# A change to a kernel

A Trainium2 kernel in raw Bass. Each change is traced through the code before it is run; then its result is given, and at the end why.

## The inputs

From the reference program:

~~~python
D_MODEL = 1024
BATCH = 1
SEQ = 512
DEPTH = 2
N_MEM = 256
N_MIXERS = 2
N_GLA = (DEPTH + 1) // 2
N_CONV = DEPTH // 2
GLA_HEADS = 4
GLA_DK = 128
GLA_DV = 256
GLA_QK = GLA_HEADS * GLA_DK
GLA_V = GLA_HEADS * GLA_DV
GLA_GATE_RANK = 16
GLA_GATE_NORM = 16.0
GLA_CHUNK = 64
CONV_CH = D_MODEL
CONV_WIDTH = 31
MEM_HEADS = 4
MEM_DH = 128
MEM_W = MEM_HEADS * MEM_DH
D_FF = 2816
ALPHA = (2 * DEPTH) ** 0.25
BETA = (8 * DEPTH) ** -0.25
LN_EPS = 1e-5
RMS_EPS = 1e-6
GLA_IN = 2 * GLA_QK + 2 * GLA_V + GLA_GATE_RANK + MEM_W
GLA_OUT_IN = GLA_V + MEM_W
CONV_IN = 2 * CONV_CH + MEM_W
CONV_OUT_IN = CONV_CH + MEM_W
kernel_name = "hybrid_gla_conformer_deepnorm_memory"
_drawn_inputs = setup_inputs
def setup_inputs(seed: int = 0) -> dict:
    key = jax.random.key(seed)
    ks = jax.random.split(key, 20)
    nrm = lambda k, shape, s: jax.random.normal(k, shape, jnp.float32) * s
    return {
        "x": nrm(ks[0], (BATCH, SEQ, D_MODEL), 1.0),
        "mem": nrm(ks[1], (BATCH, N_MEM, D_MODEL), 1.0),
        "ln_g": 1.0 + nrm(ks[2], (DEPTH, 3, D_MODEL), 0.01),
        "ln_b": nrm(ks[3], (DEPTH, 3, D_MODEL), 0.01),
        "ffn1_w_gu": nrm(ks[4], (DEPTH, D_MODEL, 2 * D_FF), D_MODEL ** -0.5),
        "ffn1_w_down": nrm(ks[5], (DEPTH, D_FF, D_MODEL), BETA * D_FF ** -0.5),
        "ffn2_w_gu": nrm(ks[6], (DEPTH, D_MODEL, 2 * D_FF), D_MODEL ** -0.5),
        "ffn2_w_down": nrm(ks[7], (DEPTH, D_FF, D_MODEL), BETA * D_FF ** -0.5),
        "mem_w_kv": nrm(ks[8], (DEPTH, D_MODEL, 2 * MEM_W), D_MODEL ** -0.5),
        "gla_w_in": nrm(ks[9], (N_GLA, D_MODEL, GLA_IN), D_MODEL ** -0.5),
        "gla_w_gate2": nrm(ks[10], (N_GLA, GLA_GATE_RANK, GLA_QK), GLA_GATE_RANK ** -0.5),
        "gla_b_gate": nrm(ks[11], (N_GLA, GLA_QK), 0.01),
        "gla_g_onorm": 1.0 + nrm(ks[12], (N_GLA, GLA_DV), 0.01),
        "gla_w_out": nrm(ks[13], (N_GLA, GLA_OUT_IN, D_MODEL), BETA * GLA_OUT_IN ** -0.5),
        "conv_w_in": nrm(ks[14], (N_CONV, D_MODEL, CONV_IN), D_MODEL ** -0.5),
        "conv_w_dw": nrm(ks[15], (N_CONV, CONV_WIDTH, CONV_CH), CONV_WIDTH ** -0.5),
        "conv_b_dw": nrm(ks[16], (N_CONV, CONV_CH), 0.01),
        "conv_ln_g": 1.0 + nrm(ks[17], (N_CONV, CONV_CH), 0.01),
        "conv_ln_b": nrm(ks[18], (N_CONV, CONV_CH), 0.01),
        "conv_w_out": nrm(ks[19], (N_CONV, CONV_OUT_IN, D_MODEL), BETA * CONV_OUT_IN ** -0.5),
    }
def setup_inputs(seed=0):
    import zlib
    import numpy as np
    out = dict(_drawn_inputs(seed))
    spreads = {}
    factors = {'gla_w_gate2': 3.108,
     'gla_b_gate': 24.252,
     'gla_g_onorm': 55.629,
     'conv_b_dw': 8.0,
     'conv_ln_g': 53.668,
     'conv_ln_b': 54.165,
     'mem': 3.328,
     'mem_w_kv': 3.24}
    for name, (base, spread) in spreads.items():
        noise = np.random.default_rng([zlib.crc32(name.encode()), seed]).standard_normal(out[name].shape)
        drawn = base * np.exp(spread * noise) if base else spread * noise
        out[name] = __import__('jax').numpy.asarray(drawn.astype(out[name].dtype))
    for name, factor in factors.items():
        out[name] = (out[name] * factor).astype(out[name].dtype)
    return out
~~~

## The kernel

This version passes the check below. Parts that the changes do not touch are left out, as marked.

~~~python
from contextlib import ExitStack
import concourse.bass as bass
from concourse import mybir
ALU = mybir.AluOpType
ACT = mybir.ActivationFunctionType
F32 = mybir.dt.float32
F32R = mybir.dt.float32r
I32 = mybir.dt.int32
AX_X = mybir.AxisListType.X
P = 128
SEQ = 512
D = 1024
DK = D // P
TB = SEQ // P
NMEM = 256
MB = NMEM // P
FF = 2816
FK = FF // P
HEADS = 4
DKH = 128
CHUNK = 64
NCH = SEQ // CHUNK
RANK = 16
WIDTH = 31
PAD = WIDTH - 1
DEPTH = 2
ALPHA = (2 * DEPTH) ** 0.25
LN_EPS = 1e-5
RMS_EPS = 1e-6
GATE_NORM = 16.0
MEM_SCALE = P ** -0.5
GLA_SCALE = DKH ** -0.5
OUT_K = 12
ALIGN = 112
ROW_G, ROW_B = 0, DEPTH * 3 * DK
ROW_BDW = 2 * ROW_B
ROW_CG, ROW_CB = ROW_BDW + DK, ROW_BDW + 2 * DK
ROW_GATE = ROW_BDW + 3 * DK
ROW_ONORM = ROW_GATE + HEADS
ROWS = ROW_ONORM + 2
KV_N = 0
N_FFN = FK + 16
FFN_N = [8, 70, 108, 168]
GLA_N, GLA_OUT_N = 46, 62
CONV_N, CONV_OUT_N = 146, 160
DIAG_N = CONV_N + 10
N_CHUNKS = 206
DOWN_K = [4, 4, 7, 7]
A_K, B_K = 4, 8
PE_C = 6
EARLY = 9
CONV_BLOCK = [0, 1, 2, 3, None, None, 6, 7, 4, 5]
TAP_BLOCK = [0, 2, 4]
GLU_BLOCK = [0, 1, 2, 3, 6, 7, 4, 5]
# ... lines 55 to 61 stand in the diff
SUMMED = FK - 2 * PLAIN
KEPT = 6
UP_BANKS = [(2, 3), (6, 7)]
LN_FFN = [0, 2, 3, 6]
LN_GLA_OUT, LN_CONV, LN_CONV_OUT = 1, 4, 5
LN_ROW = {0: 0, 1: 1, 2: 2, 3: 3, 5: 4, 6: 5}
HALVED = [6, 4, 6, 6, DK, 4, 6]
UNIT = [0, 2, 4, 6, 8, 9, 11]
HALF = SEQ // 2
def before(counts):
    return [sum(counts[:i]) for i in range(len(counts))]
Y_BASE = before(HALVED)
ACC_BASE = before([d - 1 for d in HALVED])
HALF_BASE = before([2 * (DK - d) for d in HALVED])
EVEN_BASE = before([6, 8, 6, 6, 0, 8, 6])
DOWN_BANKS = [(0, 1), (6, 7), (2, 3), ((0, 1), (6, 4))]
OUT_BANKS = [(0, 1), (2, 3), ((0, 1, 2, 3), (0, 1, 2, 3))]
FIN_BANK = [7, 6, 4, 7]
ROW_BANK = [(2, 3), (0, 1)]
LAST_ROWS = [(0, 0, 0, 4), (0, 1, 0, 4), (1, 0, 0, 4), (1, 1, 0, 2), (1, 1, 2, 2)]
def half_no(ln, h, d):
    return HALF_BASE[ln] + (DK - HALVED[ln]) * h + d - HALVED[ln]
def half_even(ln, h, d):
    first = HALVED[ln]
    return EVEN_BASE[ln] + first // 2 + (DK - first) * h + (d - first) // (1 + h) + 1
def x_base(ln, h=1):
    return DK * (UNIT[ln] + h + 1)
def tokens(ln, h):
    return slice(0, SEQ) if HALVED[ln] == DK else slice(HALF * h, HALF * h + HALF)
def blocks(ln, h):
    return range(TB) if HALVED[ln] == DK else range(2 * h, 2 * h + 2)
RES_BASE = [0, 16, 32, 48, 64, 64, 80]
RES_PER = 2
def gated_by(f, i):
    return PER_FFN * f + (2 * i if isinstance(i, int) and i < PLAIN else 4 * i - 2 * PLAIN)
def summed(f, i, g):
    return SUMMED * f - 2 * PLAIN + 2 * i + g
def build(nc, a, out):
    kv_dram = nc.dram_tensor("kv_scratch", (DEPTH, P, 2048), F32, kind="Internal").ap()
    diag_dram = nc.dram_tensor("diag_scratch", (len(TAPS_K), 2, P, 8, 2 * P), F32, kind="Internal").ap()
    lo_dram = nc.dram_tensor("lo_scratch", (EARLY, P, 8, 256), F32, kind="Internal").ap()
    with ExitStack() as ctx:
        def sem(name):
            return ctx.enter_context(nc.semaphore(name))
        def views(*specs):
            got = []
            with ExitStack() as part:
                for n, (name, shape, dt) in enumerate(specs):
                    got.append(part.enter_context(nc.sbuf_tensor(name, shape, dt)))
            return got
        def sb(name, shape, dt=F32):
            return ctx.enter_context(nc.sbuf_tensor(name, shape, dt))
        w_tap_hi = sb("w_tap_hi", [P, 2 * WIDTH], F32R)
        w_tap_lo = sb("w_tap_lo", [P, 2 * WIDTH], F32R)
        tiny = sb("tiny", [P, 72])
        prm = sb("prm", [P, ROWS])
        w_dw = sb("w_dw", [P, DK * WIDTH])
        ident = sb("ident", [P, P])
        ones = sb("ones", [P, P])
        small = sb("small", [P, 16])
        exp_last = sb("exp_last", [P, HEADS, NCH])
        align = sb("align", [P, ALIGN])
        xhi = sb("xhi", [P, DK, SEQ], F32R)
# ... lines 125 to 131 left out
        diag_tmp, = views(("diag_tmp", [P, 8, 2 * P], F32R))
# ... lines 133 to 202 left out
            sem(n) for n in ("rows_loaded", "first_loaded", "consts", "gate_w_loaded"))
        x_loaded = [sem("x_loaded0"), sem("x_loaded1")]
        mem_loaded = [sem("mem_loaded0"), sem("mem_loaded1")]
        raw_loaded = [sem("raw_loaded0"), sem("raw_loaded1")]
        hi_ready, lo_ready, w_used = sem("hi_ready"), sem("lo_ready"), sem("w_used")
        tr_done, tr_evac = sem("tr_done"), sem("tr_evac")
        mem_hi_ready, mem_ready = sem("mem_hi_ready"), sem("mem_ready")
        kv_evac, kv_stored, kv_loaded, first_hi, first_lo = (
            sem(n) for n in ("kv_evac", "kv_stored", "kv_loaded", "first_hi", "first_lo"))
        silu_done, mul_done, h_hi_done, h_done = (
            sem(n) for n in ("silu_done", "mul_done", "h_hi_done", "h_done"))
        y_even, y_evac, res_done, u0_ready, u_acc, q_acc, sq_done = (
            sem(n) for n in ("y_even", "y_evac", "res_done", "u0_ready", "u_acc", "q_acc", "sq_done"))
        shift_mm, shift_ready, stats_mm, stat_step, var_ready, rs_ready, rstd_diag, mean_mm, rstd_mm = (
            sem(n) for n in ("shift_mm", "shift_ready", "stats_mm", "stat_step", "var_ready",
                             "rs_ready", "rstd_diag", "mean_mm", "rstd_mm"))
        y_half, u_half, sq_half, q_half = (sem(n) for n in ("y_half", "u_half", "sq_half", "q_half"))
        centred, normed, affine_done, x_hi_ready, x_ready = (
            sem(n) for n in ("centred", "normed", "affine_done", "x_hi_ready", "x_ready"))
        gla_evac, z_mm, gate_act, gate_in, gate_chain, exps, prods = (
            sem(n) for n in ("gla_evac", "z_mm", "gate_act", "gate_in", "gate_chain",
                             "exps", "prods"))
        scores_mm, max_done, neg_max_done, p_exp, inv_done, p_norm, pt_mm, pt_evac, mo_mm, mo_hi_done, mo_done = (
            sem(n) for n in ("scores_mm", "max_done", "neg_max_done", "p_exp", "inv_done", "p_norm",
                             "pt_mm", "pt_evac", "mo_mm", "mo_hi_done", "mo_done"))
        kdt_mm, kdt_evac, att_mm, att_evac, ds_mm, state_done, o_mm, o_read, ss_done = (
            sem(n) for n in ("kdt_mm", "kdt_evac", "att_mm", "att_evac", "ds_mm", "state_done",
                             "o_mm", "o_read", "ss_done"))
        reset_done, att_clear, tap_init = sem("reset_done"), sem("att_clear"), sem("tap_init")
        rms_mm, rms_var, rms_rs, rms_diag, rms_bcast, y_scaled, y_ready, y_hi_done, y_done, gla_masks = (
            sem(n) for n in ("rms_mm", "rms_var", "rms_rs", "rms_diag", "rms_bcast", "y_scaled",
                             "y_ready", "y_hi_done", "y_done", "gla_masks"))
        diag_built, diag_stored = sem("diag_built"), sem("diag_stored")
        diag_loaded = [sem("diag_loaded0"), sem("diag_loaded1")]
        early_loaded, early_hi_done, early_done, early_stored = (
            sem(n) for n in ("early_loaded", "early_hi_done", "early_done", "early_stored"))
        conv_lo_loaded = [sem("conv_lo_loaded0"), sem("conv_lo_loaded1")]
        w_sum, ex_hi_ready, ex_lo_ready, part_mm, part_done, t_sum, t_hi_ready, t_ready = (
            sem(n) for n in ("w_sum", "ex_hi_ready", "ex_lo_ready", "part_mm", "part_done", "t_sum", "t_hi_ready", "t_ready"))
        conv_evac, glu_done, taps_done, conv_pad, tap_split, cin_hi_done, cin_done = (
            sem(n) for n in ("conv_evac", "glu_done", "taps_done", "conv_pad", "tap_split",
                             "cin_hi_done", "cin_done"))
        fin_mm, fin_act, fin_dve, out_stored = (sem(n) for n in ("fin_mm", "fin_act", "fin_dve", "out_stored"))
        gain_loaded, fin_rows, rows_centred, b_hi_done = (
            sem(n) for n in ("gain_loaded", "fin_rows", "rows_centred", "b_hi_done"))
        second_loaded, second_hi, second_lo = (sem(n) for n in ("second_loaded", "second_hi", "second_lo"))
        third_hi, third_lo, fin_pool = sem("third_hi"), sem("third_lo"), sem("fin_pool")
        block = ctx.enter_context(nc.Block())
        @block.sync
        def _(sp):
            def load(n, s, src, free=None):
                if not isinstance(n, int) or n >= 2:
                    if free is None:
                        sp.wait_ge(lo_ready, n - 1)
                    else:
                        sp.wait_ge(hi_ready, free)
                sp.dma_start(raw[:, s, 0:src.shape[1], 0:src.shape[2]], src).then_inc(raw_loaded[s], 16)
            def cols(w, c0, width=256):
                return w[:, :, bass.ds(c0, width)]
            def ffn(f):
                layer, which = divmod(f, 2)
                w_gu = a["ffn1_w_gu" if which == 0 else "ffn2_w_gu"][layer].rearrange("(k p) n -> p k n", p=P)
                w_dn = a["ffn1_w_down" if which == 0 else "ffn2_w_down"][layer].rearrange("(k p) n -> p k n", p=P)
# ... lines 266 to 272 stand in the diff
                        if i in (1, 2):
                            diagonal_store(2 * i - 2)
# ... lines 275 to 282 stand in the diff
                        load(n0 + 2 * i + 1, 1, cols(w_gu, i * 256 + FF))
                    def early_load(e):
                        sp.dma_start(early_raw[:, :, :], cols(w_conv[:, 4 * (f - 1):4 * f, :], e * 256 + 256)).then_inc(early_loaded, 16)
                    def early_store(e):
                        to = lo_dram[bass.ds(e, 1), :, 4 * (f - 1):4 * f, :].rearrange("e p k n -> p (e k) n")
# ... lines 288 to 296 stand in the diff
                            gate_and_up(i)
                            sp.wait_ge(early_done, EARLY * (f - 1) + i - 1)
                            early_store(i - 3)
                            early_load(i - 2)
                    else:
                        with sp.Fori(0, FK // 2) as i:
                            gate_and_up(i)
                n0 += FK
                def down_loads(p, cs):
                    for c in cs:
                        k, kc = sum(DOWN_K[:c]), DOWN_K[c]
                        load(n0 + 4 * p + c, c % 2, cols(w_dn[:, k:k + kc, :], p * 256))
                down_loads(0, (0, 1))
                if f in (1, 2):
# ... lines 311 to 320 stand in the diff
                kc = TAPS_K[g]
                sp.wait_ge(w_used, DIAG_N + g - 1)
                for half, to in enumerate((whi, wlo)):
                    sp.dma_start(to[:, g % 2, 0:kc, :].bitcast(F32), diag_dram[g, half, :, 0:kc, :]).then_inc(diag_loaded[g % 2], 16)
            def out_proj(w, n0, free=None):
                w = w.rearrange("(k p) n -> p k n", p=P)
                wa, wb = w[:, B_K:B_K + A_K, :], w[:, 0:B_K, :]
                load(n0, 0, cols(wa, 0), free)
                load(n0 + 1, 1, cols(wa, 256), free)
                if free is not None:
                    diagonals(2)
                    diagonals(3)
                load(n0 + 2, 0, cols(wb, 0))
                load(n0 + 3, 1, cols(wb, 256))
                load(n0 + 4, 0, cols(wa, 512))
                load(n0 + 5, 1, cols(wa, 768))
                load(n0 + 6, 0, cols(wb, 512))
                load(n0 + 7, 1, cols(wb, 768))
            def load_parameters():
                r0 = 0
                for name, rows in (("ln_g", DEPTH * 3 * DK), ("ln_b", DEPTH * 3 * DK), ("conv_b_dw", DK),
                                   ("conv_ln_g", DK), ("conv_ln_b", DK), ("gla_b_gate", HEADS), ("gla_g_onorm", 2)):
                    src = a[name]
                    src = (src.rearrange("l w (k p) -> (l w k) p", p=P) if len(src.shape) == 3
                           else src.rearrange("l (k p) -> (l k) p", p=P))
                    sp.dma_start(rows_in[r0:r0 + rows, :], src).then_inc(rows_loaded, 16)
                    r0 += rows
                sp.dma_start(dw_in[:, :], a["conv_w_dw"][0]).then_inc(rows_loaded, 16)
            mem = a["mem"][0].rearrange("(b p) d -> p b d", p=P)
            w0 = a["mem_w_kv"][0].rearrange("(k p) n -> p k n", p=P)
            for i in range(2):
                half = slice(4 * i, 4 * i + 4)
                sp.dma_start(mem_in[:, :, i * 512:(i + 1) * 512], mem[:, :, i * 512:(i + 1) * 512]).then_inc(mem_loaded[i], 16)
                sp.dma_start(raw[:, 0, half, :], w0[:, half, 0:256]).then_inc(raw_loaded[0] if i else first_loaded, 16)
            x_rows = a["x"][0].rearrange("(b p) d -> p b d", p=P)
            sp.dma_start(raw[:, 1, 0:4, :], w0[:, 0:4, 256:512]).then_inc(second_loaded, 16)
            sp.dma_start(raw[:, 1, 4:8, :], w0[:, 4:8, 256:512]).then_inc(raw_loaded[1], 16)
            for n in range(2, 8):
                w = a["mem_w_kv"][n // 4].rearrange("(k p) n -> p k n", p=P)
                load(KV_N + n, n % 2, cols(w, n % 4 * 256))
                if n in (5, 6):
                    i = n - 5
                    sp.dma_start(xin[:, :, i * 512:(i + 1) * 512], x_rows[:, :, i * 512:(i + 1) * 512]).then_inc(x_loaded[i], 16)
            load_parameters()
            ffn(0)
            w = a["gla_w_in"][0].rearrange("(k p) n -> p k n", p=P)
            n = GLA_N
            load(n, 0, cols(w, 3088))
            load(n + 1, 1, cols(w, 3344))
            load(n + 2, 0, cols(w[:, 0:4, :], 3072, RANK))
            load(n + 3, 1, cols(w[:, 4:8, :], 3072, RANK))
            sp.wait_ge(x_ready, x_base(LN_FFN[0]) + DK)
            sp.wait_ge(kv_stored, 64)
            sp.dma_start(kv_of[0], kv_dram[0]).then_inc(kv_loaded, 16)
            with sp.Fori(0, 6) as i:
                load(n + 4 + 2 * i, 0, cols(w, i * 512))
                load(n + 5 + 2 * i, 1, cols(w, i * 512 + 256))
            out_proj(a["gla_w_out"][0], GLA_OUT_N)
            ffn(1)
            ffn(2)
            w = a["conv_w_in"][0].rearrange("(k p) n -> p k n", p=P)
            n = CONV_N
            def conv_load(j, free=None):
                if CONV_BLOCK[j] is None:
                    load(n + j, j % 2, cols(w, 2 * D + 256 * (j - 4)), free)
# ... lines 386 to 391 left out
                for g in range(2):
                    sp.dma_start(raw[:, j % 2, :, g * P:(g + 1) * P],
                                 cols(w, g * D + c * P, P)).then_inc(raw_loaded[j % 2], 16)
# ... lines 395 to 408 left out
            sp.wait_ge(diag_stored, 16 * 2 * len(TAPS_K))
# ... lines 410 to 432 left out
        def _(pool):
# ... lines 434 to 437 left out
            def split_lo_blocks(n, s, kc=8, after_dve=False):
# ... lines 439 to 441 left out
                lo_blocks(wlo[:, s], raw[:, s], whi[:, s], range(kc)).then_inc(lo_ready, 1)
            def split_lo(n, s, kc=8, width=256, after_dve=False):
# ... lines 444 to 446 left out
                nc.gpsimd.tensor_tensor(wlo[:, s, 0:kc, 0:width], raw[:, s, 0:kc, 0:width],
                                        whi[:, s, 0:kc, 0:width].bitcast(F32), ALU.subtract).then_inc(lo_ready, 1)
# ... lines 449 to 453 left out
                    lo_blocks(to[:, 1, A_K * i:A_K * i + A_K, :], raw[:, i], to[:, 0, A_K * i:A_K * i + A_K, :],
                              range(A_K)).then_inc(lo_ready, 1)
            def lo_of(base, ks, tok, lo, hi):
                for k in ks:
                    pool.wait_ge(x_hi_ready, base + k + 1)
                    if base:
                        pool.wait_ge(affine_done, base - DK + k + 1)
                    nc.gpsimd.tensor_tensor(lo[:, k, tok], u[:, k, tok], hi[:, k, tok].bitcast(F32),
                                            ALU.subtract).then_inc(x_ready, 1)
            def rsqrt(ln, h):
                part = slice(blocks(ln, h)[0], blocks(ln, h)[-1] + 1)
                pool.wait_ge(var_ready, UNIT[ln] + h + 1)
                nc.gpsimd.tensor_tensor(rs[:, part], var[:, part], minus_half[:, part], ALU.pow).then_inc(rs_ready, 1)
            def norm(ln):
                rsqrt(ln, 0)
                lo_of(x_base(ln, 0), range(DK), tokens(ln, 0), xlo, xhi)
                rsqrt(ln, 1)
                lo_of(x_base(ln, 1), range(DK), tokens(ln, 1), xlo, xhi)
            def weight_sums(f, i, s):
                q = summed(f, i, s)
                pool.wait_ge(raw_loaded[s], 16 * (FFN_N[f] // 2 + (3 if f == 3 else 1) + i))
                if not isinstance(q, int) or q >= 2:
                    pool.wait_ge(ex_lo_ready, 2 * q - 2)
                w = raw[:, s, :, :]
                a11, a12, a21, a22 = w[:, 0:4, 0:P], w[:, 4:8, 0:P], w[:, 0:4, P:2 * P], w[:, 4:8, P:2 * P]
                nc.gpsimd.tensor_tensor(s12[s][:, 0], a21, a22, ALU.add).then_inc(w_sum, 1)
                pool.wait_ge(w_sum, 4 * q + 1)
                nc.gpsimd.tensor_tensor(s12[s][:, 1], s12[s][:, 0], a11, ALU.add).then_inc(w_sum, 1)
                nc.gpsimd.tensor_tensor(a21, a21, a11, ALU.add).then_inc(w_sum, 1)
                pool.wait_ge(w_sum, 4 * q + 2)
                if not isinstance(q, int) or q >= 1:
                    pool.wait_ge(ex_lo_ready, 2 * q - 1)
                nc.gpsimd.tensor_tensor(s4, a12, s12[s][:, 1], ALU.add).then_inc(w_sum, 1)
            def all_weight_sums(f):
                pool.wait_ge(t_ready, 4 * f + 4)
                with pool.Fori(PLAIN, FK // 2) as i:
                    weight_sums(f, i, 0)
                    weight_sums(f, i, 1)
            nc.gpsimd.memset(ones[:, :], 1.0).then_inc(consts, 1)
            nc.gpsimd.memset(ident[:, :], 0.0).then_inc(consts, 1)
            pool.wait_ge(consts, 2)
            nc.gpsimd.affine_select(out=ident[:, :], in_=ident[:, :], compare_op=ALU.not_equal, fill=1.0,
                                    base=0, pattern=[[-1, P]], channel_multiplier=1).then_inc(consts, 1)
            nc.gpsimd.memset(minus_half, -0.5).then_inc(consts, 1)
            lo_of(0, range(DK), slice(0, SEQ), xlo, xhi)
            pool.wait_ge(tap_split, 1)
            nc.gpsimd.tensor_tensor(w_tap_lo[:, :], w_dw[:, PE_C * WIDTH:(PE_C + 2) * WIDTH], w_tap_hi[:, :].bitcast(F32),
                                    ALU.subtract).then_inc(tap_split, 1)
            pool.wait_ge(tap_split, 2)
            def diagonal(i):
                g, kc = i // 2, TAPS_K[i // 2]
                if i:
                    pool.wait_ge(diag_stored, 16 * i)
                values = (w_tap_lo if i % 2 else w_tap_hi)[:, :].bitcast(F32).rearrange("p (t j) -> p j t", t=2)
                for t in range(2):
                    last = nc.gpsimd.tensor_tensor(
                        diag_tmp[:, 0:kc, t * P:(t + 1) * P],
                        ident[:, :].rearrange("p (a c) -> p a c", a=1).to_broadcast([P, kc, P]),
                        values[:, sum(TAPS_K[:g]):sum(TAPS_K[:g]) + kc, t:t + 1].to_broadcast([P, kc, P]), ALU.mult)
                last.then_inc(diag_built, 1)
            for d in range(3):
                diagonal(d)
            pool.wait_ge(t_ready, 4)
# ... lines 517 to 525 stand in the diff
            pool.wait_ge(gla_masks, 1)
            m = att_mask.rearrange("p (b i) -> p b i", b=TB)
            nc.gpsimd.affine_select(out=m, in_=m, compare_op=ALU.is_ge, fill=0.0, base=0,
                                    pattern=[[0, TB], [1, P]], channel_multiplier=-1).then_inc(gla_masks, 1)
            pool.wait_ge(gla_masks, 2)
            nc.gpsimd.memset(m[0:CHUNK, :, CHUNK:P], 0.0).then_inc(gla_masks, 1)
            for s in range(2):
                pool.wait_ge(hi_ready, GLA_N + 2 + s + 1)
                pool.wait_ge(lo_ready, GLA_N + 2 + s)
                nc.gpsimd.tensor_tensor(whi[:, s, 0:4, RANK:2 * RANK], raw[:, s, 0:4, 0:RANK],
                                        whi[:, s, 0:4, 0:RANK].bitcast(F32), ALU.subtract).then_inc(lo_ready, 1)
            split_lo(GLA_N + 5, 1, after_dve=True)
            with pool.Fori(1, 5) as i:
                split_lo(GLA_N + 4 + 2 * i, 0)
                split_lo(GLA_N + 5 + 2 * i, 1)
            split_lo_blocks(GLA_N + 14, 0)
            split_lo_blocks(GLA_N + 15, 1)
            pool.wait_ge(rms_var, 1)
            nc.gpsimd.tensor_tensor(rms_r, rms_v, minus_half, ALU.pow).then_inc(rms_rs, 1)
            split_lo_blocks(GLA_OUT_N, 0, A_K)
            split_lo_blocks(GLA_OUT_N + 1, 1, A_K)
            split_lo_blocks(GLA_OUT_N + 3, 1, B_K, after_dve=True)
# ... lines 548 to 553 stand in the diff
            norm(LN_FFN[2])
            nc.gpsimd.memset(conv_in[:, :, 0:PAD], 0.0).then_inc(conv_pad, 1)
            pool.wait_ge(hi_ready, CONV_OUT_N + 3)
            pool.wait_ge(lo_ready, CONV_OUT_N + 2)
            lo_blocks(wlo[:, 0], raw[:, 0], whi[:, 0], range(2))
            rsqrt(LN_CONV, 0)
            pool.wait_ge(rstd_diag, UNIT[LN_CONV] + 1)
            lo_blocks(wlo[:, 0], raw[:, 0], whi[:, 0], range(2, B_K)).then_inc(lo_ready, 1)
            pool.wait_ge(raw_loaded[1], 16 * (CONV_OUT_N // 2 + 4))
            pool.wait_ge(mo_mm, 2 * HEADS)
            nc.gpsimd.tensor_copy(b_hi_c[:, :, :], raw[:, 1, :, :]).then_inc(b_hi_done, 1)
            pool.wait_ge(b_hi_done, 1)
            pool.wait_ge(w_used, DIAG_N + len(TAPS_K))
            lo_blocks(b_lo_c, raw[:, 1], b_hi_c, range(8)).then_inc(lo_ready, 1)
            spare_lo_parts(LN_CONV_OUT, CONV_OUT_N)
            split_lo_blocks(CONV_OUT_N + 7, 1, B_K, after_dve=True)
            norm(LN_CONV_OUT)
            all_weight_sums(3)
            rsqrt(LN_FFN[3], 0)
            rsqrt(LN_FFN[3], 1)
            pool.wait_ge(rs_ready, UNIT[LN_FFN[3]] + 2)
            pool.wait_ge(gain_loaded, 64)
            pool.wait_ge(rows_centred, 1)
            rows = out_tok[:, 0:4, 2, :]
            nc.gpsimd.tensor_tensor(rows, rows, rs[:, 2:3].rearrange("p (a b) -> p a b", a=1).to_broadcast([P, 4, P]),
                                    ALU.mult).then_inc(fin_pool, 1)
            pool.wait_ge(fin_pool, 1)
            nc.gpsimd.tensor_tensor(rows, rows, offset[0].rearrange("p (k e) -> p k e", k=4), ALU.add).then_inc(fin_pool, 1)
        @block.scalar
        def _(act):
            def split_hi(turn, s, kc=8, width=256, late=False, used=None):
                n = 2 * turn + s
                if isinstance(n, int) and n >= N_CHUNKS:
                    return
                if not isinstance(n, int) or n >= 2:
                    act.wait_ge(w_used, n - 1 if used is None else used)
                loads = turn + 1 if not isinstance(turn, int) or n < DIAG_N else turn + 3
                if late:
                    loads = turn + 3
                elif isinstance(n, int) and CONV_N <= n < DIAG_N:
                    loads += sum(c is not None for c in CONV_BLOCK[s:n - CONV_N + 1:2])
                act.wait_ge(raw_loaded[s], 16 * loads)
                nc.scalar.copy(whi[:, s, 0:kc, 0:width], raw[:, s, 0:kc, 0:width]).then_inc(hi_ready, 1)
            def extra_hi(f, i, s):
                q = summed(f, i, s)
                act.wait_ge(w_sum, 4 * q + 4)
                nc.scalar.copy(ex_hi[s][:, 2], s4).then_inc(ex_hi_ready, 1)
                nc.scalar.copy(ex_hi[s][:, 0:2], s12[s][:, :, :, :]).then_inc(ex_hi_ready, 1)
            def next_hi(f, i, s):
                last = isinstance(i, int) and i == FK // 2 - 1
                if not isinstance(i, int) or PLAIN <= i + 1 < FK // 2:
                    act.wait_ge(w_sum, 4 * summed(f, i + 1, s) + 4)
                split_hi(FFN_N[f] // 2 + i + 1, s, DOWN_K[s] if last else 8, late=f == 3)
            def h_hi_parts(f, ks):
                for k in ks:
                    nc.scalar.copy(h_hi[:, k, :], hid[:, k, :]).then_inc(h_hi_done, 1)
            def ffn_pair(f, i):
                by_sums = not isinstance(i, int) or i >= PLAIN
                sums_next = not isinstance(i, int) or PLAIN <= i + 1 < FK // 2
                act.wait_ge(w_used, FFN_N[f] + 2 * i + 1)
                next_hi(f, i, 0)
                if not isinstance(i, int) or f + i > 0:
                    act.wait_ge(mul_done, gated_by(f, i))
# ... lines 617 to 823 left out
            def step(j, kc=8, width=256):
                act.wait_ge(w_used, GLA_N + j + 1)
                split_hi(t0 + (j + 2) // 2, j % 2, kc, width)
# ... lines 827 to 920 left out
            def conv_step(j, kc=8):
                act.wait_ge(w_used, CONV_N + j + 1)
                split_hi(t0 + (j + 2) // 2, j % 2, kc)
            def gated(j):
                n, b = GLU_EVAC.index(2 * (j + 1)), 2 * (j % 2)
# ... lines 926 to 958 left out
            act.sem_inc(hi_ready, len(TAPS_K))
# ... lines 960 to 996 left out
        def _(dve):
            def split_lo(n, s, kc=8, width=256):
# ... lines 999 to 1001 left out
                nc.vector.tensor_tensor(wlo[:, s, 0:kc, 0:width], raw[:, s, 0:kc, 0:width],
                                        whi[:, s, 0:kc, 0:width].bitcast(F32), ALU.subtract).then_inc(lo_ready, 1)
# ... lines 1004 to 1140 left out
                add_square(ln, 2 * p + 1, 1)
            def half_block(ln, h, d, n_used, coef, banks):
                tok, no = tokens(ln, h), half_no(ln, h, d)
                dve.wait_ge(res_done, RES_BASE[ln] + RES_PER * (d + 1))
                if h == 1 and d % 2:
                    dve.wait_ge(w_used, n_used - (DK - 1 - d) // 2)
                else:
                    dve.wait_ge(y_even, half_even(ln, h, d))
                nc.vector.scalar_tensor_tensor(out=u[:, d, tok], in0=bank[banks[h][d - HALVED[ln]]][:, tok], scalar=coef,
                                               in1=u[:, d, tok], op0=ALU.mult, op1=ALU.add).then_inc(y_half, 1)
                if d == HALVED[ln]:
                    dve.wait_ge(u_acc, ACC_BASE[ln] + HALVED[ln] - 1)
                else:
                    dve.wait_ge(u_half, no)
                dve.wait_ge(y_half, no + 1)
                nc.vector.tensor_tensor(usum[:, tok], usum[:, tok], u[:, d, tok], ALU.add).then_inc(u_half, 1)
            def half_square(ln, h, d):
                tok, no = tokens(ln, h), half_no(ln, h, d)
                if d == HALVED[ln]:
                    dve.wait_ge(q_acc, ACC_BASE[ln] + HALVED[ln] - 1)
                else:
                    dve.wait_ge(q_half, no)
                dve.wait_ge(sq_half, no + 1)
                nc.vector.tensor_tensor(qsum[:, tok], qsum[:, tok], sq[d % 2][:, tok], ALU.add).then_inc(q_half, 1)
            def norm_by_halves(ln, n_used, coef, banks, n):
                if n is not None:
                    split_lo(n, 0)
                half_block(ln, 0, 6, None, coef, banks)
                half_block(ln, 0, 7, None, coef, banks)
                half_square(ln, 0, 6)
                half_square(ln, 0, 7)
                norm(ln, 0)
                half_block(ln, 1, 6, None, coef, banks)
                half_block(ln, 1, 7, n_used, coef, banks)
                half_square(ln, 1, 6)
                half_square(ln, 1, 7)
                if n is None:
                    last_rows(ln)
                    return
                split_lo(n + 1, 1)
                norm(ln, 1)
            def spare_split_lo(n):
                dve.wait_ge(hi_ready, n + 1)
                dve.wait_ge(lo_ready, n)
                nc.vector.tensor_tensor(spare_lo[:, 0:DOWN_K[2], :], raw[:, 0, 0:DOWN_K[2], :],
                                        spare_hi[:, 0:DOWN_K[2], :].bitcast(F32), ALU.subtract).then_inc(lo_ready, 1)
            def residual_ffn(f, ln, n0):
                if 0 < f < 3:
                    dve.wait_ge(early_stored, 16 * (EARLY * f + 1))
                for p in range(4):
                    if p == 0:
                        split_lo(n0 + 1, 1, DOWN_K[1])
                        h_lo_parts(f, range(KEPT, 14))
                    if p == 3:
                        spare_split_lo(n0 + 14)
                    else:
                        split_lo(n0 + 4 * p + 2, 0, DOWN_K[2])
                    if p == 0:
                        h_lo_parts(f, range(14, FK))
                    split_lo(n0 + 4 * p + 3, 1, DOWN_K[3])
                    if p < 3:
                        split_lo(n0 + 4 * p + 4, 0, DOWN_K[0])
                        if p == 2:
# ... lines 1204 to 1210 stand in the diff
            def residual_out(ln, n0):
                residual_pair(ln, 0, n0 + 3, 1.0, OUT_BANKS[0], scaled=(0,) if ln == LN_CONV_OUT else ())
                split_lo(n0 + 6, 0)
                residual_pair(ln, 1, n0 + 4, 1.0, OUT_BANKS[1])
                for h in range(2):
                    for d in (4, 6):
                        if h == 0:
                            scaled_x(ln, d)
                            scaled_x(ln, d + 1)
                        half_block(ln, h, d, n0 + 8, 1.0, OUT_BANKS[2])
                        half_block(ln, h, d + 1, n0 + 8, 1.0, OUT_BANKS[2])
                        half_square(ln, h, d)
                        half_square(ln, h, d + 1)
                        if h and d == 4:
                            split_lo(n0 + 8, 0)
                    if h:
                        split_lo(n0 + 9, 1)
                    norm(ln, h)
            def statistics(ln, h):
                unit, bs = UNIT[ln] + h, blocks(ln, h)
                part, c0, nb = slice(bs[0], bs[-1] + 1), 2 * bs[0], len(bs)
                dve.wait_ge(stats_mm, unit + 1)
                nc.vector.tensor_scalar(mean_sq[:, c0:c0 + 2 * nb], bank[5][:, c0:c0 + 2 * nb], 1.0 / D, None,
                                        ALU.mult).then_inc(stat_step, 1)
                dve.wait_ge(stat_step, 3 * unit + 1)
                nc.vector.tensor_tensor(sq_mean[:, part], mean_sq[:, c0:c0 + nb], mean_sq[:, c0:c0 + nb],
                                        ALU.mult).then_inc(stat_step, 1)
                dve.wait_ge(stat_step, 3 * unit + 2)
                nc.vector.tensor_tensor(var[:, part], mean_sq[:, c0 + nb:c0 + 2 * nb], sq_mean[:, part],
                                        ALU.subtract).then_inc(stat_step, 1)
                dve.wait_ge(stat_step, 3 * unit + 3)
                nc.vector.tensor_scalar(var[:, part], var[:, part], 0.0, LN_EPS, ALU.max, ALU.add).then_inc(var_ready, 1)
            def last_rows(ln):
                unit = UNIT[ln] + 1
                statistics(ln, 1)
                dve.wait_ge(gain_loaded, 64)
                for n in range(4):
                    j, b = divmod(n, 2)
                    dve.wait_ge(fin_rows, n + 1)
                    nc.vector.scalar_tensor_tensor(out=out_tok[:, 4 * j:4 * j + 4, 2 + b, :],
                                                   in0=bank[ROW_BANK[b][j]][:, :].rearrange("p (k e) -> p k e", k=4),
                                                   scalar=mean_sq[:, 4 + b:5 + b], in1=gain[j].rearrange("p (k e) -> p k e", k=4),
                                                   op0=ALU.subtract, op1=ALU.mult).then_inc(rows_centred, 1)
                dve.wait_ge(rs_ready, unit + 1)
                for j, b, k0, kn in LAST_ROWS[1:]:
                    rows = out_tok[:, 4 * j + k0:4 * j + k0 + kn, 2 + b, :]
                    dve.wait_ge(rows_centred, 2 * j + b + 1)
                    nc.vector.scalar_tensor_tensor(out=rows, in0=rows, scalar=rs[:, 2 + b:3 + b],
                                                   in1=offset[j].rearrange("p (k e) -> p k e", k=4)[:, k0:k0 + kn, :],
                                                   op0=ALU.mult, op1=ALU.add).then_inc(fin_dve, 1)
            def c_low(ks):
                for k in ks:
                    dve.wait_ge(x_hi_ready, x_base(LN_CONV, 0) + k + 1)
                    dve.wait_ge(affine_done, x_base(LN_CONV, 0) - DK + k + 1)
                    nc.vector.tensor_tensor(c_lo[:, k, :], u[:, k, :], c_hi[:, k, :].bitcast(F32),
                                            ALU.subtract).then_inc(x_ready, 1)
            def norm(ln, h):
                unit, tok, bs = UNIT[ln] + h, tokens(ln, h), blocks(ln, h)
                part = slice(bs[0], bs[-1] + 1)
                statistics(ln, h)
                def centre(k):
                    nc.vector.scalar_tensor_tensor(out=u[:, k, tok], in0=mean_at(ln), scalar=-1.0 / D, in1=u[:, k, tok],
                                                   op0=ALU.mult, op1=ALU.add).then_inc(centred, 1)
# ... lines 1274 to 1487 left out
            def after_diagonals():
                dve.sem_inc(lo_ready, 7 + len(TAPS_K))
            def taps(i, between, lag=0):
                at = {}
                for pos in range(WIDTH + lag):
                    for t, j in ((0, pos), (1, pos - lag)):
# ... lines 1494 to 1498 left out
                        if j == 0:
                            dve.wait_ge(glu_done, GLU_BLOCK.index(c) + 1)
# ... lines 1501 to 1532 left out
            def pe_blocks():
                dve.wait_ge(w_used, DIAG_N + len(TAPS_K))
# ... lines 1535 to 1579 left out
        def _(pe):
# ... lines 1581 to 1696 left out
            def seven_products(f, i, g):
# ... lines 1698 to 1700 left out
                def weight(rows, cols):
                    return whi[:, g, rows, cols], wlo[:, g, rows, cols]
# ... lines 1703 to 1723 left out
            def down_pair(f, p):
                ln, n = LN_FFN[f], FFN_N[f] + FK + 4 * p
                k0 = 0
                for c, kc in enumerate(DOWN_K):
                    pe.wait_ge(lo_ready, n + c + 1)
                    if p == 0:
                        pe.wait_ge(h_done, FK * f + k0 + kc)
# ... lines 1731 to 1734 left out
                    for t in range(2):
                        for k in range(k0, k0 + kc):
# ... lines 1737 to 1742 left out
                    k0 += kc
# ... lines 1744 to 2040 left out
            for h in range(HEADS):
# ... lines 2042 to 2049 left out
                for e in range(2):
# ... lines 2051 to 2053 left out
                    cols = slice(h * 256 + e * P, h * 256 + (e + 1) * P)
                    for b in range(TB):
                        nc.tensor.matmul(to[:, b * P:(b + 1) * P], v_tok[:, b, cols], att[h % 2][:, b, :],
# ... lines 2057 to 2085 left out
            def diag_chunk(g, between=None):
# ... lines 2087 to 2090 left out
                for j in range(TAPS_K[g]):
                    tap = sum(TAPS_K[:g]) + j
# ... lines 2093 to 2192 left out
~~~

## The check

Each version is built for the chip and then run in the instruction-level simulator with its race detector on. The run must end, and the outputs must be finite and agree with the reference within bounds. A version can fail by a data race, a semaphore race, a deadlock, NaN or inf, wrong values, a read of memory that it has not written, or a refusal by the build. The simulator fills memory that was never written with NaN and refuses most reads of bytes that still belong to an earlier tile.

## Change 1, to the kernel above

~~~diff
--- before.py
+++ after.py
@@ -55,7 +55,7 @@
 GLU_EVAC = [2, 4, 6, 8, 14, 16, 18, 20]
 LATE = 3
 TAPS_K = [8, 8, 7, 7]
-DIAG_PAIR = [3, 5, 7]
+DIAG_DOWN = [3, 4]
 PE_TAPS = sum(TAPS_K)
 PLAIN = 2
 PER_FFN = 2 * FK - 2 * PLAIN
@@ -266,7 +266,8 @@
                 n0 = FFN_N[f]
                 def diagonal_store(d):
                     sp.wait_ge(diag_built, d + 1)
-                    sp.dma_start(diag_dram[d // 2, d % 2], diag_tmp[:, :, :].bitcast(F32)).then_inc(diag_stored, 16)
+                    kc = TAPS_K[d // 2]
+                    sp.dma_start(diag_dram[d // 2, d % 2, :, 0:kc, :], diag_tmp[:, 0:kc, :].bitcast(F32)).then_inc(diag_stored, 16)
                 if f == 0:
                     for i in range(FK // 2):
                         load(n0 + 2 * i, 0, cols(w_gu, i * 256))
@@ -275,8 +276,6 @@
                         load(n0 + 2 * i + 1, 1, cols(w_gu, i * 256 + FF))
                         if i == 1:
                             diagonal_store(1)
-                        if i - 1 in DIAG_PAIR:
-                            diagonal_store(3 + DIAG_PAIR.index(i - 1))
                 else:
                     def gate_and_up(i):
                         load(n0 + 2 * i, 0, cols(w_gu, i * 256))
@@ -288,9 +287,20 @@
                         sp.dma_start(to, early_lo[:, :, :].bitcast(F32)).then_inc(early_stored, 16)
                     w_conv = a["conv_w_in"][0].rearrange("(k p) n -> p k n", p=P)
                     if f < 3:
+                        d = DIAG_DOWN[-1] + 1
                         gate_and_up(0)
-                        gate_and_up(1)
-                        gate_and_up(2)
+                        if f == 1:
+                            load(n0 + 2, 0, cols(w_gu, 256))
+                            diagonal_store(d)
+                            load(n0 + 3, 1, cols(w_gu, 256 + FF))
+                            diagonal_store(d + 1)
+                            load(n0 + 4, 0, cols(w_gu, 512))
+                            diagonal_store(d + 2)
+                            load(n0 + 5, 1, cols(w_gu, 512 + FF))
+                            sp.wait_ge(diag_stored, 16 * 2 * len(TAPS_K))
+                        else:
+                            gate_and_up(1)
+                            gate_and_up(2)
                         sp.wait_ge(x_ready, x_base((LN_GLA_OUT, LN_FFN[1])[f - 1]) + DK)
                         early_load(0)
                         with sp.Fori(3, FK // 2) as i:
@@ -311,10 +321,10 @@
                     sp.wait_ge(early_done, EARLY * f + 1)
                     early_store(EARLY - 1)
                 if f == 0:
-                    diagonal_store(6)
+                    diagonal_store(DIAG_DOWN[0])
                 down_loads(0, (2, 3))
                 if f == 0:
-                    diagonal_store(7)
+                    diagonal_store(DIAG_DOWN[1])
                 with sp.Fori(1, 4) as p:
                     down_loads(p, range(4))
             def diagonals(g):
@@ -517,9 +527,7 @@
             for i in range(PLAIN, FK // 2):
                 weight_sums(0, i, 0)
                 weight_sums(0, i, 1)
-                if i in DIAG_PAIR:
-                    diagonal(3 + DIAG_PAIR.index(i))
-            for d in (6, 7):
+            for d in DIAG_DOWN:
                 diagonal(d)
             norm(LN_FFN[0])
             nc.gpsimd.memset(att_mask, 1.0).then_inc(gla_masks, 1)
@@ -548,6 +556,8 @@
             spare_lo_parts(LN_GLA_OUT, GLA_OUT_N)
             split_lo_blocks(GLA_OUT_N + 7, 1, B_K, after_dve=True)
             norm(LN_GLA_OUT)
+            for d in range(DIAG_DOWN[-1] + 1, 2 * len(TAPS_K)):
+                diagonal(d)
             all_weight_sums(1)
             norm(LN_FFN[1])
             all_weight_sums(2)
@@ -1204,7 +1214,7 @@
                             for d in range(4, DK):
                                 scaled_x(ln, d)
                         if f == 0 and p == 0:
-                            dve.wait_ge(diag_stored, 16 * 2 * len(TAPS_K))
+                            dve.wait_ge(diag_stored, 16 * (DIAG_DOWN[-1] + 1))
                         residual_pair(ln, p, n0 + 4 * p + 4, 0.5, DOWN_BANKS[p], (n0 + 4 * p + 5, 1, DOWN_K[1]),
                                       (4, 5) if p == 2 else ())
                 norm_by_halves(ln, n0 + 16, 0.5, DOWN_BANKS[3], n0 + 16 if f < 3 else None)
~~~

### Trace

1. The diff, hunk by hunk.
- Hunk 1: `DIAG_PAIR = [3, 5, 7]` is replaced by `DIAG_DOWN = [3, 4]`.
- Hunk 2: `diagonal_store(d)` copies only rows `0:kc` of `diag_tmp` into `diag_dram`; semaphores `diag_built`, `diag_stored`.
- Hunk 3: the SP stores of diagonals 3, 4, 5 leave the gate/up loop of `f == 0`.
- Hunk 4: for `f == 1`, stores 5, 6, 7 go between the loads `n0 + 2` to `n0 + 5`, followed by `wait_ge(diag_stored, 128)`.
- Hunk 5: the stores among the down loads of `f == 0` become 3 and 4 in place of 6 and 7.
- Hunk 6: Pool builds diagonals 3 and 4 after the weight sums of FFN 0.
- Hunk 7: Pool builds diagonals 5, 6, 7 between `norm(LN_GLA_OUT)` and `all_weight_sums(1)`; it writes `diag_tmp`.
- Hunk 8: the DVE wait in `residual_ffn` drops from 128 to 80.

2. Counts. Pool builds in the order 0, 1, 2 (`for d in range(3)`), 3, 4, then 5, 6, 7. SP stores 0, 1 (at `i == 1`), 2 (at `i == 2`), 3, 4, then 5, 6, 7. `diagonal_store(d)` waits for `diag_built >= d + 1`, and `diagonal(i)` waits for `diag_stored >= 16 * i`. Build i + 1 needs store i complete, so one store at most is in flight on `diag_stored`. The totals stay 8 and 128, and each wait value is met by one increment only.

3. The narrowed store. `TAPS_K = [8, 8, 7, 7]` gives kc = 8 for d = 0 to 3 and kc = 7 for d = 4 to 7. `diagonal` writes `diag_tmp[:, 0:kc, t * P:(t + 1) * P]` for both t, so the store reads what was just written. Is the unwritten row 7 of `diag_dram[2]` or `diag_dram[3]` read? `diagonals(g)` loads `diag_dram[g, half, :, 0:kc, :]` with `kc = TAPS_K[g]`, which stays inside the stored rows. The SBUF side keeps 128 partitions in dim 0. The wait `sp.wait_ge(diag_stored, 16 * 2 * len(TAPS_K))` at line 409 is still reachable.

4. FFN 0, deadlock. With `n0 = 8 + 22 = 30`, SP issues loads 30 and 31, store 3, loads 32 and 33, store 4. Store 3 needs Pool's `diagonal(3)`, which follows the last `weight_sums(0, 10, 1)` and waits for `diag_stored >= 48`; store 2 was issued at `i == 2`. `diagonal(4)` waits for 64, that is store 3. The weight sums wait on `raw_loaded` for gate/up chunks up to 29, all issued before store 3. Loads 32 and 33 wait for `lo_ready` 31 and 32; chunk 31 is split by DVE in `split_lo(n0 + 1, 1, DOWN_K[1])`, ahead of the DVE wait on `diag_stored`. DVE's wait for 80 is met by store 4, and no cycle forms.

5. FFN 1, deadlock. `n0 = 70`. SP issues loads 70, 71, then 72 (waits `lo_ready >= 71`), store 5, load 73 (`lo_ready >= 72`), store 6, load 74 (`lo_ready >= 73`), store 7, load 75 (`lo_ready >= 74`).
- Store 5 needs `diagonal(5)`, after Pool's `norm(LN_GLA_OUT)`. That norm needs the output projection, chunks 62 to 69, whose loads precede FFN 1 on SP.
- `lo_ready` 71 and 72 come from DVE's `split_lo(n0 + 8, 0)` and `split_lo(n0 + 9, 1)` in `residual_out` with `n0 = 62`, chunks 70 and 71, with no diagonal wait printed there.
- `lo_ready` 73 and 74 are the splits of chunks 72 and 73, pair `i = 1`. `PLAIN = 2`, so `next_hi` takes the `w_sum` wait only for `PLAIN <= i + 1`; for `i = 0` it is skipped, and these two splits do not need Pool's weight sums. The DVE lines for those splits are left out.
- Pool's `diagonal(7)` needs store 6, and `all_weight_sums(1)` first needs load 74, which SP issues before store 7 and without waiting on it. Store 7 needs only `diagonal(7)`.

The chain load 74, store 7, load 75, sums of pair 2 runs forward in every link.

6. Neighbours on Pool. The new builds read `ident`, `w_tap_hi` and `w_tap_lo`, all allocated by `sb(...)` for the whole kernel and written at the start, behind `consts` and `tap_split`. They write only `diag_tmp`, and the two writes of one build cover disjoint columns. Operands are SBUF only, legal for GpSimd. The removed blocks carried the waits `diag_stored` and `diag_built` alone, and both move along with the calls.

7. The longer life of `diag_tmp`. It is made by `views(...)`, which closes its `ExitStack` on return, so its bytes are free for tensors allocated afterwards. The old DVE wait for 128 before `residual_pair` at `f == 0, p == 0` shows that something written from there on shares those bytes. The new wait of 80 equals the five stores of FFN 0, so that write is still ordered after store 4. The question is what occupies the bytes during builds 5 to 7 and stores 5 to 7.
- Before build 5: Pool has just run `lo_of(...)` for both halves of `LN_GLA_OUT`, which waited on `x_hi_ready` and `affine_done` for every k and read `u[:, k, tok]`. Work of that norm upstream of those increments is complete. Pool's own reads of `u` finish with `x_ready` increments, but the new loop has no wait on `x_ready`; `diagonal(5)` waits only for `diag_stored >= 80`, long met. If `diag_tmp` overlaps `u`, this is a same-engine write after read, each core working on its own 16 partitions in both instructions. The Trainium skill's GPSIMD Engine Reference warns about partitions written by a different core, which is not the case here.
- After store 7: the new `sp.wait_ge(diag_stored, 128)` precedes `early_load(0)` and every load from chunk 76 on. So `early_raw`, `early_lo`, the down projection and `residual_ffn(1)` come after the last read of `diag_tmp`.
- In between: FFN 1 pairs 0 and 1 may run beside the builds, writing `hid`. The same pairs of FFN 0 ran beside builds 0 to 5 in the passing version, under the same names, so those addresses are disjoint from `diag_tmp` or were ordered by waits not printed.
- `diag_tmp` is 8 × 256 × 4 = 8192 bytes per partition, half of a `[P, DK, SEQ]` fp32 tensor. The DVE code has `scaled_x(ln, d)` for d = 4 to 7 only at `p == 2`, after the 80 wait.

The allocation lines 125 to 131 and 133 to 202 are left out, so the partner of those bytes cannot be named.

8. Values. Build i picks `w_tap_lo if i % 2 else w_tap_hi` and `g = i // 2`, and the store goes to `diag_dram[d // 2, d % 2]` with the same index; the arithmetic is untouched. No space is added, and `d` in hunk 4 is a local integer 5.

9. Weighing. The printed lines show matched counts, no cycle and no unwritten read. The riskiest new access is Pool's write of `diag_tmp` in builds 5 to 7 with its store, over reused bytes. It is closed at the front by its place after `norm(LN_GLA_OUT)` and at the back by `sp.wait_ge(diag_stored, 16 * 2 * len(TAPS_K))` before `early_load(0)`. A data race or stale-tile read through the unprinted overlap is possible but not shown; a deadlock through the unprinted DVE splits ranks below it. The forecast is a pass.

Verdict before the run: it passes the check (chance of passing: 66 in 100).

### Result

The version passed the check. It also gave the right result on a Trainium2 chip.

## Why change 1 passed

A near version read memory that it had not written, or went out of bounds:

~~~text
RuntimeError: Attempt to read data for sbuf tensor diag_tmp (id: 25) accessed memory that's potentially conflicting with
  - scratch (line 113, 
~~~

From that version to this one:

~~~diff
--- before.py
+++ after.py
@@ -267,5 +267,6 @@
                 def diagonal_store(d):
                     sp.wait_ge(diag_built, d + 1)
-                    sp.dma_start(diag_dram[d // 2, d % 2], diag_tmp[:, :, :].bitcast(F32)).then_inc(diag_stored, 16)
+                    kc = TAPS_K[d // 2]
+                    sp.dma_start(diag_dram[d // 2, d % 2, :, 0:kc, :], diag_tmp[:, 0:kc, :].bitcast(F32)).then_inc(diag_stored, 16)
                 if f == 0:
                     for i in range(FK // 2):
~~~

The easiest place to break was the reuse of `diag_tmp` for diagonals 5 to 7, after its bytes have been lent out. `views(...)` frees them on return, and the message names `scratch` as a tensor on the same bytes.

`TAPS_K[d // 2]` is 8 for d = 0 to 3 and 7 for d = 4 to 7, and `diagonal` writes only `diag_tmp[:, 0:kc, t * P:(t + 1) * P]`. Builds 4 to 7 leave row 7 untouched. The near version stored `diag_tmp[:, :, :]`, all 8 rows.

At store 4, row 7 likely still held build 3's data. DVE's wait is now `16 * (DIAG_DOWN[-1] + 1)` = 80, so `scratch` can be written after store 4. Store 5 is then likely the one that read row 7 holding `scratch` data; the message does not name the store.

The rule is the check's: most reads of bytes that belong to another tile are refused, this store's among them. `diag_tmp[:, 0:kc, :]` makes each store read only what its build wrote.

The full-width store stood in the earlier passing kernel too. There DVE waited for `diag_stored` at 128, so all eight stores likely came before that reuse.

`diagonals(g)` reloads only `0:kc`, so the stray row would likely be harmless on a chip (not run).

The trace in hindsight. The forecast rested on steps 3 and 7. Step 3 checked the deciding line, "the store reads what was just written", and step 7 saw that the bytes are shared after the wait of 80. The two were never joined, so the narrowing was not seen as the needed guard against a stale row 7.

Step 7's "precedes `early_load(0)` and every load from chunk 76 on" holds when recounted. Step 7 is false in "only at `p == 2`": `residual_out` also calls `scaled_x` for d = 4 to 7, when `h == 0`. It is too wide in "ran beside builds 0 to 5": in the earlier kernel Pool made builds 3, 4 and 5 only after the weight sums of pairs 3, 5 and 7. Neither slip decided the verdict.

Step 5 rested on left-out DVE splits, and step 7 on left-out allocations. The pass settles the deadlock and race doubts; the message names one partner, `scratch`.

To carry over. When a change moves later uses of a buffer past the point where its bytes are lent to another tensor, check that every later read covers only the rows rewritten since. A full-shape store after a partial `0:kc` write picks up the other tensor's bytes.
